# Depthwise-convolution row prefetch in two half-length buffers, interleaved PE order in the RWKV solve and chain, and smaller scratch tiles in the chain and group norm

A Trainium2 kernel in Tile, reviewed for correctness before it was run.

## The reference

~~~python
import jax, jax.numpy as jnp
from jax import lax
import numpy as np
D_MODEL = 1024
BATCH = 1
SEQ = 512
DEPTH = 1
CHUNK = 64
CONV_WIDTH = 31
CONV_DIM = D_MODEL
RWKV_DIM = D_MODEL
RWKV_HEAD = 64
RWKV_HEADS = RWKV_DIM // RWKV_HEAD
DECAY_LORA = 64
AAA_LORA = 64
GATE_LORA = 128
D_FF = 4 * D_MODEL
N_BRANCH = 2
RMS_EPS = 1e-6
LN_EPS = 1e-5
GN_EPS = 64e-5
RWKV_COLS = 3 * RWKV_DIM + DECAY_LORA + AAA_LORA + GATE_LORA
IN_COLS = 2 * CONV_DIM + RWKV_COLS + N_BRANCH * D_MODEL
kernel_name = 'hybrid_conformer_rwkv7_adaln_block'
def rms_norm(x, gain):
    xf = x.astype(jnp.float32)
    y = xf * lax.rsqrt(jnp.mean(xf * xf, axis=-1, keepdims=True) + RMS_EPS)
    return (y * gain.astype(jnp.float32)).astype(x.dtype)
def layer_norm(x, gain, bias):
    xf = x.astype(jnp.float32)
    mu = jnp.mean(xf, axis=-1, keepdims=True)
    var = jnp.mean(jnp.square(xf - mu), axis=-1, keepdims=True)
    y = (xf - mu) * lax.rsqrt(var + LN_EPS)
    return (y * gain.astype(jnp.float32) + bias.astype(jnp.float32)).astype(x.dtype)
def modulate(h, shift, scale):
    return h * (1.0 + scale[:, None, :]) + shift[:, None, :]
def conformer_conv(u, conv_w, conv_b, ln_g, ln_b, w_pw, b_pw):
    za, zb = jnp.split(u, 2, axis=-1)
    z = za * jax.nn.sigmoid(zb)
    z = lax.conv_general_dilated(
        z, conv_w[:, None, :].astype(z.dtype), window_strides=(1,),
        padding=[(CONV_WIDTH - 1, 0)],
        dimension_numbers=('NWC', 'WIO', 'NWC'),
        feature_group_count=CONV_DIM) + conv_b
    z = jax.nn.silu(layer_norm(z, ln_g, ln_b))
    return z @ w_pw + b_pw
def rwkv7_scan(r, w, k, v, a, b):
    bsz, _, h, n = r.shape
    def step(S, inp):
        r_t, w_t, k_t, v_t, a_t, b_t = inp
        Sa = jnp.einsum('bhij,bhj->bhi', S, a_t)
        S = S * w_t[:, :, None, :] + Sa[..., None] * b_t[:, :, None, :] + v_t[..., None] * k_t[:, :, None, :]
        y = jnp.einsum('bhij,bhj->bhi', S, r_t)
        return S, y
    xs = tuple(jnp.moveaxis(t, 1, 0) for t in (r, w, k, v, a, b))
    S0 = jnp.zeros((bsz, h, n, n), jnp.float32)
    _, ys = lax.scan(step, S0, xs)
    return jnp.moveaxis(ys, 0, 1)
def rwkv7_mix(u, mix, w0, w2, a0, a2, g2, k_k, k_a, r_k, gn_g, gn_b, w_o):
    bsz, t, _ = u.shape
    u_prev = jnp.pad(u, ((0, 0), (1, 0), (0, 0)))[:, :-1]
    u = u + mix * (u_prev - u)
    r, k, v, xw, xa, xg = jnp.split(
        u, [RWKV_DIM, 2 * RWKV_DIM, 3 * RWKV_DIM, 3 * RWKV_DIM + DECAY_LORA,
            3 * RWKV_DIM + DECAY_LORA + AAA_LORA], axis=-1)
    w_log = -jax.nn.softplus(-(w0 + jnp.tanh(xw) @ w2)) - 0.5
    decay = jnp.exp(-jnp.exp(w_log.astype(jnp.float32)))
    a = jax.nn.sigmoid(a0 + xa @ a2)
    g = jax.nn.sigmoid(xg) @ g2
    hs = (bsz, t, RWKV_HEADS, RWKV_HEAD)
    kk = (k * k_k).astype(jnp.float32).reshape(hs)
    kk = kk / jnp.maximum(jnp.linalg.norm(kk, axis=-1, keepdims=True), 1e-12)
    k = k * (1.0 + (a - 1.0) * k_a)
    r_h, k_h, v_h = r.reshape(hs), k.reshape(hs), v.reshape(hs)
    a_h = a.astype(jnp.float32).reshape(hs)
    y = rwkv7_scan(r_h.astype(jnp.float32), decay.reshape(hs), k_h.astype(jnp.float32),
                   v_h.astype(jnp.float32), -kk, kk * a_h)
    mu = jnp.mean(y, axis=-1, keepdims=True)
    var = jnp.mean(jnp.square(y - mu), axis=-1, keepdims=True)
    y = ((y - mu) * lax.rsqrt(var + GN_EPS)).reshape(bsz, t, RWKV_DIM)
    y = (y * gn_g.astype(jnp.float32) + gn_b.astype(jnp.float32)).astype(u.dtype)
    bonus = (jnp.sum(r_h * k_h * r_k, axis=-1, keepdims=True) * v_h).reshape(bsz, t, RWKV_DIM)
    return ((y + bonus) * g) @ w_o
def hybrid_layer(x, c, w_ada, b_ada, g_norm1, w_in, conv_w, conv_b, conv_ln_g, conv_ln_b,
                 w_conv_pw, b_conv_pw, rwkv_mix, rwkv_w0, rwkv_w2, rwkv_a0, rwkv_a2, rwkv_g2,
                 rwkv_k_k, rwkv_k_a, rwkv_r_k, rwkv_gn_g, rwkv_gn_b, w_rwkv_o, w_out,
                 g_norm2, w_ff1, w_ff2):
    mod = jax.nn.silu(c) @ w_ada + b_ada
    shift1, scale1, gate1, shift2, scale2, gate2 = jnp.split(mod, 6, axis=-1)
    h = modulate(rms_norm(x, g_norm1), shift1, scale1)
    u = h @ w_in
    u_conv, u_rwkv, u_gate = jnp.split(u, [2 * CONV_DIM, 2 * CONV_DIM + RWKV_COLS], axis=-1)
    y_conv = conformer_conv(u_conv, conv_w, conv_b, conv_ln_g, conv_ln_b, w_conv_pw, b_conv_pw)
    y_rwkv = rwkv7_mix(u_rwkv, rwkv_mix, rwkv_w0, rwkv_w2, rwkv_a0, rwkv_a2, rwkv_g2,
                       rwkv_k_k, rwkv_k_a, rwkv_r_k, rwkv_gn_g, rwkv_gn_b, w_rwkv_o)
    g_conv, g_rwkv = jnp.split(jax.nn.sigmoid(u_gate), N_BRANCH, axis=-1)
    merged = g_conv * y_conv + g_rwkv * y_rwkv
    x = x + gate1[:, None, :] * (merged @ w_out)
    h2 = modulate(rms_norm(x, g_norm2), shift2, scale2)
    ff = jnp.square(jax.nn.relu(h2 @ w_ff1)) @ w_ff2
    return x + gate2[:, None, :] * ff
def setup_inputs(seed: int = 0) -> dict:
    key = jax.random.key(seed)
    ks = iter(jax.random.split(key, 40))
    f32 = jnp.float32
    L, D = DEPTH, D_MODEL
    def nrm(shape, scale):
        return jax.random.normal(next(ks), shape, f32) * scale
    return {
        'x': nrm((BATCH, SEQ, D), 1.0),
        'c': nrm((BATCH, D), 1.0),
        'w_ada': nrm((L, D, 6 * D), 0.5 * D ** -0.5),
        'b_ada': nrm((L, 6 * D), 0.01),
        'g_norm1': 1.0 + nrm((L, D), 0.02),
        'w_in': nrm((L, D, IN_COLS), D ** -0.5),
        'conv_w': nrm((L, CONV_WIDTH, CONV_DIM), CONV_WIDTH ** -0.5),
        'conv_b': nrm((L, CONV_DIM), 0.01),
        'conv_ln_g': 1.0 + nrm((L, CONV_DIM), 0.02),
        'conv_ln_b': nrm((L, CONV_DIM), 0.01),
        'w_conv_pw': nrm((L, CONV_DIM, D), CONV_DIM ** -0.5),
        'b_conv_pw': nrm((L, D), 0.01),
        'rwkv_mix': jax.random.uniform(next(ks), (L, RWKV_COLS), f32),
        'rwkv_w0': jax.random.uniform(next(ks), (L, RWKV_DIM), f32, -6.0, 1.0),
        'rwkv_w2': nrm((L, DECAY_LORA, RWKV_DIM), 0.5 * DECAY_LORA ** -0.5),
        'rwkv_a0': nrm((L, RWKV_DIM), 0.5),
        'rwkv_a2': nrm((L, AAA_LORA, RWKV_DIM), AAA_LORA ** -0.5),
        'rwkv_g2': nrm((L, GATE_LORA, RWKV_DIM), GATE_LORA ** -0.5),
        'rwkv_k_k': 0.85 + nrm((L, RWKV_DIM), 0.05),
        'rwkv_k_a': 1.0 + nrm((L, RWKV_DIM), 0.05),
        'rwkv_r_k': nrm((L, RWKV_HEADS, RWKV_HEAD), 0.1),
        'rwkv_gn_g': 1.0 + nrm((L, RWKV_DIM), 0.02),
        'rwkv_gn_b': nrm((L, RWKV_DIM), 0.01),
        'w_rwkv_o': nrm((L, RWKV_DIM, D), RWKV_DIM ** -0.5),
        'w_out': nrm((L, D, D), D ** -0.5),
        'g_norm2': 1.0 + nrm((L, D), 0.02),
        'w_ff1': nrm((L, D, D_FF), D ** -0.5),
        'w_ff2': nrm((L, D_FF, D), D_FF ** -0.5),
        'g_final': 1.0 + nrm((D,), 0.02),
    }
def reference(x, c, w_ada, b_ada, g_norm1, w_in, conv_w, conv_b, conv_ln_g, conv_ln_b,
              w_conv_pw, b_conv_pw, rwkv_mix, rwkv_w0, rwkv_w2, rwkv_a0, rwkv_a2, rwkv_g2,
              rwkv_k_k, rwkv_k_a, rwkv_r_k, rwkv_gn_g, rwkv_gn_b, w_rwkv_o, w_out,
              g_norm2, w_ff1, w_ff2, g_final):
    for l in range(DEPTH):
        x = hybrid_layer(x, c, w_ada[l], b_ada[l], g_norm1[l], w_in[l], conv_w[l], conv_b[l],
                         conv_ln_g[l], conv_ln_b[l], w_conv_pw[l], b_conv_pw[l], rwkv_mix[l],
                         rwkv_w0[l], rwkv_w2[l], rwkv_a0[l], rwkv_a2[l], rwkv_g2[l], rwkv_k_k[l],
                         rwkv_k_a[l], rwkv_r_k[l], rwkv_gn_g[l], rwkv_gn_b[l], w_rwkv_o[l],
                         w_out[l], g_norm2[l], w_ff1[l], w_ff2[l])
    return rms_norm(x, g_final)
_first_inputs = setup_inputs
def setup_inputs(seed=0):
    import zlib
    import numpy as np
    out = dict(_first_inputs(seed))
    spreads = {}
    factors = {'b_ada': 3.737,
     'g_norm1': 8.0,
     'conv_b': 200.0,
     'conv_ln_g': 200.0,
     'conv_ln_b': 200.0,
     'b_conv_pw': 200.0,
     'rwkv_w2': 64.0,
     'rwkv_a0': 3.477,
     'rwkv_k_k': 200.0,
     'rwkv_k_a': 7.461,
     'rwkv_gn_g': 200.0,
     'rwkv_gn_b': 200.0,
     'g_norm2': 51.072,
     'g_final': 20.377,
     'conv_w': 7.179,
     'w_conv_pw': 6.041,
     'rwkv_w0': 8.0}
    for name, (base, spread) in spreads.items():
        noise = np.random.default_rng([zlib.crc32(name.encode()), seed]).standard_normal(out[name].shape)
        drawn = base * np.exp(spread * noise) if base else spread * noise
        out[name] = __import__('jax').numpy.asarray(drawn.astype(out[name].dtype))
    for name, factor in factors.items():
        out[name] = (out[name] * factor).astype(out[name].dtype)
    return out
_narrow_inputs = setup_inputs
def setup_inputs(seed=0):
    out = dict(_narrow_inputs(seed))
    wider = {'conv_ln_g': 3.76,
     'conv_ln_b': 7.1,
     'b_conv_pw': 12.0,
     'rwkv_k_k': 12.0,
     'rwkv_gn_g': 12.0,
     'rwkv_gn_b': 12.0,
     'g_final': 3.05}
    for name, times in wider.items():
        mean = out[name].mean()
        out[name] = (mean + times * (out[name] - mean)).astype(out[name].dtype)
    return out
_drawn_inputs = setup_inputs
def setup_inputs(seed=0):
    import zlib
    import numpy as np
    out = dict(_drawn_inputs(seed))
    spreads = {}
    factors = {'rwkv_gn_b': 3.303}
    for name, (base, spread) in spreads.items():
        noise = np.random.default_rng([zlib.crc32(name.encode()), seed]).standard_normal(out[name].shape)
        drawn = base * np.exp(spread * noise) if base else spread * noise
        out[name] = __import__('jax').numpy.asarray(drawn.astype(out[name].dtype))
    for name, factor in factors.items():
        out[name] = (out[name] * factor).astype(out[name].dtype)
    return out
~~~

## The kernel before

This version passed the check below.

Parts that the change does not touch are left out, as marked.

~~~python
from contextlib import ExitStack, contextmanager
import concourse.bass as bass
import concourse.tile as tile
from concourse import mybir
from concourse._compat import with_exitstack
F32 = mybir.dt.float32
F32R = mybir.dt.float32r
AF = mybir.ActivationFunctionType
ALU = mybir.AluOpType
AX = mybir.AxisListType
PSUM = bass.MemoryType.PSUM
P = 128
T = 512
D = 1024
KC = 8
C = 64
NCH = 8
TAPS = 31
TQ, TG = 4, 8
WINDOWS = ("tctcgg|g", "tctcgg|tg", "tcgc|tggg", "tggg|ggg")
FORWARD = {
    "k": (10, 10, 10, 10), "solve": (127, 153, 48, -153), "window": (0, 7, -47, -43), "chain": (-98, 348, 51, 37),
    "post": (64, 3, 0, 359), "between": (49, 49, 49, 49), "norm": (300,), "silu": (-100,), "amid": (500,),
}
PREP_AT = (0, 6)
SOLVE_AT = (1, 13, 13, 13)
NORM_AT, NORM_STEP = 63, 9
POST_AT = 5
EARLY = 2
PAD = TAPS
ZW = PAD + T
ZS = T + TQ * (TG - 1)
KAPPA = 0.6065306597126334
VEC = {}
_n = 0
for _name, _w in (
    ("c", 8), ("b_ada", 48), ("g_norm1", 8), ("conv_b", 8), ("ln_g", 8), ("ln_b", 8), ("b_pw", 8),
    ("mix", 26), ("w0", 8), ("a0", 8), ("k_k", 8), ("k_a", 8), ("r_k", 8), ("gn_g", 8), ("gn_b", 8),
    ("g_norm2", 8), ("g_final", 8), ("conv_w", 8 * TQ * TG),
):
    VEC[_name] = (_n, _w)
    _n += _w
NVEC = _n
CST = {}
_n = 0
for _name, _w in (("e4", 512), ("ident", 128), ("gmask", 128), ("blk32", 32), ("stk", 32), ("blk", 128)):
    CST[_name] = (_n, _w)
    _n += _w
NCST = _n
@with_exitstack
def tile_block(ctx: ExitStack, tc: tile.TileContext, xT, vec, cst, x0, w_ada, w_in, w2a2, g2w,
               w_pw, w_o, w_out, w_ff1, w_ff2, out):
    nc = tc.nc
    sb = ctx.enter_context(tc.tile_pool(name="sb", bufs=1))
    pools = {}
    ps = ctx.enter_context(tc.tile_pool(name="ps", bufs=1, space=PSUM))
    dve, act, pool, pe = nc.vector, nc.scalar, nc.gpsimd, nc.tensor
    cnt = [0]
    def nm(s):
        cnt[0] += 1
        return f"{s}{cnt[0]}"
    @contextmanager
    def forward(section, g=0, shift=True):
        off = FORWARD[section][g]
        if not off:
            yield
            return
        with tc.high_priority(offset=off):
            a = tc.cur_priority
            yield
            n = tc.cur_priority - a
        if shift:
            tc.cur_priority += n
    A2 = {"BK", "Pt", "s4", "X", "tm", "TT", "kk", "co", "w2t"}
    def t2k(shape=(P, T), dt=F32, tag="t2k", bufs=9):
        home = sb if tag == "t2k" else pools["A2" if tag in A2 else "A"]
        return home.tile(list(shape), dt, name=nm(tag), tag=tag, bufs=bufs)
    def b8(dt=F32, shape=(P, 4, T)):
        return sb.tile(list(shape), dt, name=nm("b8"), tag="b8", bufs=4)
    def g8(dt=F32, shape=(P, 4, T)):
        return pools["B"].tile(list(shape), dt, name=nm("g8"), tag="g8", bufs=8)
    def psum(tag, bufs, shape=(P, T), name=None):
        return ps.tile(list(shape), F32, name=nm(name or tag), tag=tag, bufs=bufs)
    def pmisc(shape=(P, T), name="misc"):
        return psum("misc", 2, shape, name)
    vt = sb.tile([P, NVEC], F32, name="vt")
    ct = sb.tile([P, NCST - P], F32, name="ct")
    def V(name, j=0, w=1):
        o = VEC[name][0] + j
# ... lines 90 to 94 left out
    ones = sb.tile([P, P], F32, name="ones")
    pool.memset(ones, 1.0)
    cmask = sb.tile([P, T], F32, name="cmask")
# ... lines 98 to 100 left out
    cols = sb.tile([P, 136], F32, name="cols")
# ... lines 102 to 110 left out
    def ada_sum(m, half, pieces, alloc, home):
        c0 = m * D + half * 512
        acc = home.tile([P, 512], F32, name=nm("asum"), tag="asum", bufs=2)
        kc, first = 0, True
        for n in pieces:
            wa = alloc(n)
            nc.sync.dma_start(wa, w_ada[kc * P:(kc + n) * P, c0:c0 + 512].rearrange("(k p) c -> p k c", p=P))
            for i in range(n):
                if first:
                    dve.tensor_scalar(acc, wa[:, i, :], csil[:, kc:kc + 1], None, ALU.mult)
                    first = False
                else:
                    dve.scalar_tensor_tensor(acc, wa[:, i, :], csil[:, kc:kc + 1], acc, ALU.mult, ALU.add)
                kc += 1
        return acc
    def ada_col(m, half, acc):
        pc, b = pmisc((P, 4)), m * 8 + half * 4
        for j in range(4):
            pe.matmul(pc[:, j:j + 1], acc[:, j * P:(j + 1) * P], ones[:, 0:1], start=True, stop=True)
        dve.tensor_tensor(ada[:, b:b + 4], pc, V("b_ada", b, 4), ALU.add)
    def rms_sum(src, ssum, kc):
        if kc == 0:
            act.activation(ssum, src, AF.Square)
        else:
            sq = sb.tile([P, T], F32, name=nm("nsq"), tag="nsq", bufs=2)
            act.activation(sq, src, AF.Square)
            dve.tensor_tensor(ssum, ssum, sq, ALU.add)
    def bcast_rows(dst, rows):
        for q in range(4):
            pe.matmul(dst[:, q * P:(q + 1) * P], e4[:, q, :], rows, start=True, stop=True)
    def rms_rows(pq, sq, start, stop):
        for q in range(4):
            pe.matmul(pq[32 * q:32 * q + 32, :], ones[:, 0:32], sq[:, q * P:(q + 1) * P], start=start, stop=stop,
                      tile_position=(0, 32 * q))
    def rms_finish(ssum, ei):
        pq = pmisc((P, P))
        rms_rows(pq, ssum, True, True)
        return rms_tail(pq, ei)
    def rms_tail(pq, ei):
        rt = sb.tile([P, P], F32, name=nm("nrm"), tag="nrm", bufs=1)
# ... lines 151 to 154 left out
        return pr
    def pair(al=None):
        t = [(al or b8)(F32R) for _ in range(2)]
        return lambda kc: t[kc // 4][:, kc % 4, :]
    last, last_low, dense_log = [None], [None], []
    def wload(src, r0, c0, own=None):
        raw = sb.tile([P, KC, P], F32, name=nm("raw"), tag="raw", bufs=2)
        nc.sync.dma_start(raw, src[r0:r0 + D, c0:c0 + P].rearrange("(k p) c -> p k c", p=P))
        wH, wL = ((own or sb).tile([P, KC, P], F32R, name=nm(n), tag="e" + n if own else n, bufs=2) for n in ("wH", "wL"))
        act.copy(wH, raw)
        last_low[0] = pool.tensor_tensor(wL, raw, wH, ALU.subtract)
        return wH, wL, raw
    def wmul(w, aH, aL):
        wH, wL, raw = w
        acc, steps = psum("mm", 3), []
        for kc in range(KC):
            steps.append(pe.matmul(acc, wH[:, kc, :], aH(kc), start=kc == 0, stop=False))
            steps.append(pe.matmul(acc, wH[:, kc, :], aL(kc), start=False, stop=False))
            steps.append(pe.matmul(acc, wL[:, kc, :], aH(kc), start=False, stop=kc == KC - 1))
        last[0] = steps[-1]
        dense_log.append(steps)
        return acc
    def dense(src, r0, c0, aH, aL):
        return wmul(wload(src, r0, c0), aH, aL)
    def after_dense():
        return tc.issue_after(last[0].ins)
    @contextmanager
    def amid(n, d=-1):
        with forward("amid", shift=False), tc.issue_after(dense_log[d][n].ins):
            yield
    def shift_mul(raw, col, eng):
        with tc.issue_after(last_low[0].ins):
            eng.tensor_tensor(raw, raw, col.unsqueeze(2).to_broadcast([P, KC, P]), ALU.mult)
        return raw
    def chunk_sum(raw):
        red = t2k((P, P))
        dve.reduce_sum(red, raw.rearrange("p k c -> p c k"), AX.X)
        return red
    def shift_col(dst, raw, col, eng):
        red = chunk_sum(shift_mul(raw, col, eng))
        with after_dense():
# ... lines 196 to 202 left out
    mid = stM.enter_context(tc.tile_pool(name="mid", bufs=1))
    st0 = ExitStack()
    start = st0.enter_context(tc.tile_pool(name="start", bufs=1))
    order = ExitStack()
    order.enter_context(tc.manual_schedule())
    xt = [start.tile([P, 4, T], F32, name=nm("xb"), tag="xb", bufs=2) for i in range(2)]
# ... lines 209 to 215 left out
    def wa_load(m, half, pieces, homes=()):
        c0, kc, r = m * D + half * 512, 0, []
        for n in pieces:
            wa = homes[kc // 4][:, kc % 4:kc % 4 + n] if homes else start.tile([P, n, 512], F32, name=nm("wa"), tag="wa", bufs=5)
# ... lines 220 to 222 left out
        return r
    def wa_sum(acc, rows, kcs, first=False):
        for kc in kcs:
            if first:
# ... lines 227 to 230 left out
    def wa_acc():
        return start.tile([P, 512], F32, name=nm("asum"), tag="asum", bufs=2)
# ... lines 233 to 239 left out
    gal = lambda dt: start.tile([P, 4, T], dt, name=nm("g8"), tag="g8", bufs=4)
    gH, gL = pair(gal), pair(gal)
    early = [D, 0, D + P, P]
    ew = [tuple((sb if n < 2 and i < 2 else start).tile([P, KC, P], dt, name=nm("ew"), tag=tag if n < 2 and i < 2 else "e" + tag,
# ... lines 244 to 246 left out
    eacc_p = [psum("mm", 3) for i in range(3)] + [psum("Y", 1)]
    def early_load(half):
        for (wH, wL, raw), c0 in zip(ew, early):
            nc.sync.dma_start(raw[:, half * 4:half * 4 + 4], w_in[half * 512:half * 512 + 512, c0:c0 + P].rearrange("(k p) c -> p k c", p=P))
    def early_high(i, half):
        k = slice(half * 4, half * 4 + 4)
        act.copy(ew[i][0][:, k], ew[i][2][:, k])
    def early_low(i, half, eng):
        wH, wL, raw = ew[i]
        k = slice(half * 4, half * 4 + 4)
# ... lines 257 to 263 left out
    def early_rows(kc):
        for i in range(4):
            early_mul(i, (kc,))
    def scale(half, pcs):
        b, o = slice(8 + half * 4, 12 + half * 4), slice(half * 4, half * 4 + 4)
        for i, pc in enumerate(pcs):
# ... lines 270 to 278 left out
    for kc in range(KC):
        sq = sb.tile([P, T], F32, name=nm("nsq"), tag="nsq", bufs=2)
# ... lines 281 to 322 left out
    early_rows(3)
    nc.sync.dma_start(vt[:, 64:], vec[:, 64:])
    w00 = wa_load(0, 0, (2, 2, 2, 2))
    w01 = wa_load(0, 1, (2, 2, 2, 2), [b8(), b8()])
# ... lines 327 to 331 left out
    for kc in range(6):
        act.activation(w00[kc], w00[kc], AF.Copy, scale=csil[:, kc:kc + 1])
        if kc:
            pool.tensor_tensor(s00, s00 if kc > 1 else w00[0], w00[kc], ALU.add)
    dve.tensor_scalar(mix1, V("mix", 0, 26), -1.0, 1.0, ALU.mult, ALU.add)
    dve.tensor_scalar(ka1, V("k_a", 0, 8), -1.0, 1.0, ALU.mult, ALU.add)
    wa_sum(s01, w01, range(KC), True)
    wa_sum(s00, w00, (6, 7))
    eacc, zs = [], {}
    nc.sync.dma_start(ct[:, 512:], cst[:, 512:NCST - P])
    blk = start.tile([P, P], F32, name="blk")
    nc.sync.dma_start(blk, cst[:, NCST - P:])
    R0 = 2 * D
    pc = pmisc((P, 8))
    for i in range(4):
# ... lines 347 to 350 left out
        if i % 2:
            zs[i // 2] = mid.tile([P, ZW], F32, name=nm("z"), tag="z", bufs=2)
            pool.memset(zs[i // 2][:, 0:PAD], 0.0)
            ea = zs[i // 2][:, PAD:]
        else:
            ea = t2k()
        eacc.append(ea)
        if i < 3:
            act.copy(ea, eacc_p[i])
        if i < 2:
            lw = [] if i == 0 else lw
            lw.append(wload(w_in, 0, R0 + 3 * D + i * P, own=start if i else None))
    dve.tensor_tensor(ada[:, 0:8], pc, V("b_ada", 0, 8), ALU.add)
    hH, hL = pair(), pair()
    lacc = [psum("mm", 3) for i in range(2)]
    rows = []
    def h_row(kc):
        t = t2k()
        if kc % 2:
            act.activation(t, x0f(kc), AF.Identity, scale=G1[:, kc:kc + 1], bias=ada[:, kc:kc + 1])
        else:
            dve.tensor_scalar(t, x0f(kc), G1[:, kc:kc + 1], ada[:, kc:kc + 1], ALU.mult, ALU.add)
        rows.append(t)
    def low_rank_mul(i, kc):
        acc, (wH, wL, raw) = lacc[i], lw[i]
        pe.matmul(acc, wH[:, kc, :], hH(kc), start=kc == 0, stop=False)
        pe.matmul(acc, wL[:, kc, :], hH(kc), start=False, stop=False)
        last[0] = pe.matmul(acc, wH[:, kc, :], hL(kc), start=False, stop=kc == KC - 1)
    h_row(0)
    h_row(1)
    for kc in range(KC):
        act.copy(hH(kc), rows[kc])
        if kc + 2 < KC:
            h_row(kc + 2)
        dve.tensor_tensor(hL(kc), rows[kc], hH(kc), ALU.subtract)
        low_rank_mul(0, kc)
        if kc < 5:
            low_rank_mul(1, kc)
        if kc == 2:
            act.copy(eacc[3], eacc_p[3])
    for kc in range(5, KC):
        low_rank_mul(1, kc)
    order.close()
    blkr = mid.tile([P, P], F32R, name="blkr")
    act.copy(blkr, blk)
    csum = mid.tile([P, T], F32, name="csum")
    dram = ctx.enter_context(tc.tile_pool(name="dram", bufs=1, space=bass.MemoryType.DRAM))
    conv_d = [dram.tile([P, T], F32, name=f"conv{j}", tag=f"conv{j}") for j in range(KC)]
    z_d = [dram.tile([P, ZW], F32, name=f"z{j}", tag=f"z{j}") for j in range(KC)]
    def conv_out(p, z):
        nc.sync.dma_start(z_d[p], z)
    xwa = t2k()
    sgx = mid.tile([P, T], F32, name="sgx")
    shifted(lacc[0], xwa, 24)
    act.activation(xwa[0:64, :], xwa[0:64, :], AF.Tanh)
    XW, XA = (mid.tile([P, T], F32R, name=n) for n in ("XW", "XA"))
    low = t2k()
    act.copy(XW[0:64], xwa[0:64])
    act.copy(XA[64:128], xwa[64:128])
    dve.tensor_tensor(low[0:64], xwa[0:64], XW[0:64], ALU.subtract)
    dve.tensor_tensor(low[64:128], xwa[64:128], XA[64:128], ALU.subtract)
    act.copy(XW[64:128], low[0:64])
    act.copy(XA[0:64], low[64:128])
    shifted(lacc[1], sgx, 25)
    act.activation(sgx, sgx, AF.Sigmoid)
    pcol = pmisc((P, 4), "pcol")
    for i in range(4):
# ... lines 418 to 420 left out
    for p in range(2):
        act.activation(eacc[2 * p], eacc[2 * p], AF.Sigmoid, bias=ecol[:, 2 * p:2 * p + 1])
        za = eacc[2 * p + 1]
        dve.scalar_tensor_tensor(za, za, ecol[:, 2 * p + 1:2 * p + 2], eacc[2 * p], ALU.add, ALU.mult)
        conv_out(p, zs[p])
    st0.close()
    def conv_in(p):
        acc_b = w_in_block(D + p * P)
        sz = t2k(tag="cv", bufs=2)
        act.activation(sz, acc_b, AF.Sigmoid)
        z = mid.tile([P, ZW], F32, name=nm("z"), tag="z", bufs=2)
        pool.memset(z[:, 0:PAD], 0.0)
        acc_a = w_in_block(p * P)
        dve.tensor_tensor(z[:, PAD:], acc_a, sz, ALU.mult)
        return z
    def conv_rows(p):
        zr = pools["A2"].tile([P, 4, ZS], F32, name=nm("zr"), tag="zr", bufs=1)
        src = z_d[p].rearrange("(q c) x -> c q x", c=32)
        for j in range(TQ):
            nc.sync.dma_start(zr[32 * j:32 * j + 32], src[:, :, j:j + ZS])
        wd = sb.tile([P, 4, TG, 32], F32, name=nm("raw"), tag="raw", bufs=2)
        w = V("conv_w", p * TQ * TG, TQ * TG).rearrange("p (q g) -> p q g", g=TG)
        for q in range(4):
            dve.tensor_tensor(wd[:, q], stk.unsqueeze(1).to_broadcast([P, TG, 32]), w[:, q].unsqueeze(2).to_broadcast([P, TG, 32]), ALU.mult)
        return zr, wd
    def conv_taps(p):
        zr, wd = conv_rows(p)
        acc, steps = psum("mm", 3), []
        for g in range(TG):
            for q in range(4):
                steps.append(pe.matmul(acc[32 * q:32 * q + 32], wd[:, q, g], zr[:, q, TQ * g:TQ * g + T], start=g == 0, stop=g == TG - 1,
                                       tile_position=(0, 32 * q)))
        last[0] = steps[-1]
        o = csum if p == 0 else sb.tile([P, T], F32, name=nm("nsq"), tag="nsq", bufs=2)
        act.activation(o, acc, AF.Identity, bias=V("conv_b", p))
        nc.sync.dma_start(conv_d[p], o)
        if p:
            pool.tensor_tensor(csum, csum, o, ALU.add)
    NB = 2
    yo_d = [dram.tile([P, T], F32, name=f"yo{j}", tag=f"yo{j}") for j in range(KC)]
    vb_d = [dram.tile([P, T], F32, name=f"vb{j}", tag=f"vb{j}") for j in range(KC)]
    def r3(ap):
        return ap.rearrange("p (c t) -> p c t", t=C)
    def atile(tag, shape, bufs=1):
        return pools["A2" if tag in A2 else "A"].tile(list(shape), F32, name=nm(tag), tag=tag, bufs=bufs)
    class Grp:
        pass
    def group_k(g):
        G = Grp()
# ... lines 470 to 472 left out
        def low_rank(p):
            w2t = pools["A2"].tile([P, 2, P], F32, name=nm("w2t"), tag="w2t", bufs=1)
            nc.sync.dma_start(w2t, w2a2[:, :, p * P:(p + 1) * P])
            w2H = pools["A2"].tile([P, 2, P], F32R, name=nm("w2H"), tag="w2H", bufs=1)
            w2L = pools["A2"].tile([P, P], F32R, name=nm("w2L"), tag="w2L", bufs=1)
            act.copy(w2H, w2t)
            for i in range(2):
                o = slice(64 * i, 64 * i + 64)
                dve.tensor_tensor(w2L[o], w2t[o, i], w2H[o, i], ALU.subtract)
            with after_dense():
                pw, pa = pmisc(name="pw"), pmisc(name="pa")
                for i, (dst, X) in enumerate(((pw, XW), (pa, XA))):
                    o = slice(64 * i, 64 * i + 64)
                    pe.matmul(dst, w2H[:, i], X, start=True, stop=False)
                    pe.matmul(dst, w2L[o], X[o], start=False, stop=True)
            sg = t2k()
            act.activation(sg, pw, AF.Sigmoid, bias=V("w0", p))
            a = t2k()
            act.activation(a, pa, AF.Sigmoid, bias=V("a0", p))
            G.sg.append(sg)
            G.a.append(a)
        for b, p in enumerate(blocks):
            k = t2k(tag="kk", bufs=2)
            shifted(w_in_block(R0 + D + p * P), k, 8 + p)
            G.k.append(k)
            low_rank(p)
        for b, p in enumerate(blocks):
            sq = t2k()
            act.activation(sq, G.k[b], AF.Square, scale=V("k_k", p))
            with after_dense():
                for q in range(4):
                    pe.matmul(pss[32 * q:32 * q + 32, b, :], blk32, sq[:, q * P:(q + 1) * P], start=True, stop=True,
                              tile_position=(0, 32 * q))
        rn = t2k((P, NB, P), tag="rn", bufs=1)
        G.sqrt = act.activation(rn, pss, AF.Sqrt)
        dve.tensor_scalar(rn, rn, 1e-12, None, ALU.max)
        dve.reciprocal(rn, rn)
        G.rn = rn
        return G
    def group_prep(g, G):
        blocks = [g * NB + b for b in range(NB)]
        G.AR = atile("AR", (P, NB, NCH, 2 * C))
        G.UV = atile("UV", (P, NB, NCH, 2, C))
        G.bkT = atile("bkT", (P, NB, NCH, 2, C))
        G.G = atile("G", (P, NB, 2, NCH, P))
        G.PC = atile("PC", (P, NB, NCH), 2)
        Pts, Pis, BKs, kps = [], [], [], []
        for b, p in enumerate(blocks):
            cum = G.sg[b]
            dve.tensor_tensor_scan(cum, cmask, cum, 0.0, ALU.mult, ALU.add)
            Pt = atile("Pt", (P, NCH, C + 1), 2)
            pool.memset(Pt[:, :, 0:1], 1.0)
            with tc.issue_after(G.sqrt.ins):
# ... lines 526 to 528 left out
            with tc.issue_after(G.sqrt.ins):
                act.activation(Pi, cum, AF.Exp, scale=KAPPA)
            Pts.append(Pt)
            Pis.append(Pi)
        def decay_k(b, p):
            k, a = G.k[b], G.a[b]
# ... lines 535 to 540 left out
            BK = atile("BK", (P, NCH, 3 * C), 2)
# ... lines 542 to 562 left out
        def products(b, p, r, v):
            BK = BKs[b]
            for cq in range(2):
                pt = pmisc((P, 4, 2, C), "bkt")
                for i in range(4):
                    pe.transpose(pt[:, i].rearrange("p e t -> p (e t)"), BK[:, cq * 4 + i, 0:2 * C], ident)
                cs = slice(cq * 4, cq * 4 + 4)
                act.copy(G.bkT[:, b, cs, 0, :], pt[:, :, 0, :])
                act.copy(G.bkT[0:64, b, cs, 1, :], pt[64:128, :, 1, :])
# ... lines 572 to 584 left out
            pool.tensor_tensor(rL, r, rH, ALU.subtract)
            G.bonus.append((rH, rL, v))
            pv = pmisc((P, 4, 2, C), "pv")
            for i in range(4):
# ... lines 589 to 592 left out
        rs, vs, G.bonus = [], [], []
        rs.append(load_r(0, blocks[0]))
        decay_k(0, blocks[0])
        mul_r(0, blocks[0], rs[0])
        vs.append(load_v(0, blocks[0]))
        decay_k(1, blocks[1])
        rs.append(load_r(1, blocks[1]))
        mul_r(1, blocks[1], rs[1])
        vs.append(load_v(1, blocks[1]))
        with amid(PREP_AT[0]):
            products(0, blocks[0], rs[0], vs[0])
        with (amid(PREP_AT[1]) if g < 2 else after_dense()):
            products(1, blocks[1], rs[1], vs[1])
        with after_dense():
            group_bonus(g, G, 0)
    def group_bonus(g, G, b):
        rH, rL, v = G.bonus[b]
        pb = pmisc(name="bonus")
        pe.matmul(pb, blkr, rH, start=True, stop=False)
        pe.matmul(pb, blkr, rL, start=False, stop=True)
        dve.tensor_tensor(v, pb, v, ALU.mult)
        nc.sync.dma_start(vb_d[g * NB + b], v)
    def group_solve(G):
        U = NB * NCH
        AD = atile("s4", (P, 2, NB, NCH, 32), 2)
# ... lines 618 to 621 left out
        AT = atile("s4", (P, 32, 32), 2)
        dve.transpose(AT, AD.rearrange("p h b c t -> p t (h b c)"))
        X = atile("X", (P, 32, 16))
        nc.sync.dma_start(X, x0.rearrange("p (t c) -> p t c", c=16))
        tmp = atile("tm", (P, 144))
        for s in range(31):
            n, w = 31 - s, s // 2 + 1
            tv = tmp[:, 0:n * w].rearrange("p (t c) -> p t c", c=w)
            dve.tensor_tensor(tv, AT[:, s + 1:32, s].unsqueeze(2).to_broadcast([P, n, w]),
                              X[:, s, 0:w].unsqueeze(1).to_broadcast([P, n, w]), ALU.mult)
            dve.tensor_tensor(X[:, s + 1:32, 0:w], X[:, s + 1:32, 0:w], tv, ALU.add)
        Xf = atile("s4", (P, 32, 16, 2), 2)
        act.copy(Xf[:, :, :, 0], X)
        dve.stream_shuffle(Xf[:, :, :, 1], X, [(i + 16) % 32 for i in range(32)])
        Xv = Xf.rearrange("p t c h -> p t (c h)")
        T1 = atile("s4", (P, 32, 32), 2)
        dve.transpose(T1.rearrange("p u c -> p c u"), Xv.rearrange("p t c -> p c t"))
        TT = atile("TT", (P, 32, 32))
        G.solved = dve.transpose(TT.rearrange("p u t -> p t u"), Xv)
        for q in range(4):
            d, e = q % 2, 1 - q // 2
            act.copy(G.G[32 * q:32 * q + 32, :, e, :, 32 * d:32 * d + 32],
                     TT[32 * q:32 * q + 32, 0:U, :].rearrange("p (b c) t -> p b c t", b=NB))
        G.T1, G.TT = T1, TT
    def group_solve2(G):
        U = NB * NCH
        T1, TT = G.T1, G.TT
        W = atile("s4", (P, U, 32), 2)
        pw = pmisc((P, U, 32), "sW")
        px = pmisc((P, NB, NCH, 32), "sX")
        for lo in (0, 64):
            e = 1 - lo // 64
            for u in range(U):
                pe.matmul(pw[lo + 32:lo + 64, u, :], G.G[lo:lo + 32, u // NCH, e, u % NCH, 32:64], T1[lo:lo + 32, u, :],
                          start=True, stop=True, tile_position=(lo, lo + 32))
            act.copy(W[lo + 32:lo + 64], pw[lo + 32:lo + 64])
            for u in range(U):
                pe.matmul(px[lo:lo + 32, u // NCH, u % NCH, :], W[lo + 32:lo + 64, u, :], TT[lo + 32:lo + 64, u, :],
                          start=True, stop=True, tile_position=(lo + 32, lo))
            act.copy(G.G[lo:lo + 32, :, e, :, 32:64], px[lo:lo + 32])
    def group_chain(G):
        Y = atile("Yt", (P, NCH // 2, NB, 2, C))
        S = None
        heads = [(b, e) for b in range(NB) for e in range(2)]
        for c in range(NCH):
            pf = psum("ch", 2, (P, NB, C))
            for b, e in heads:
                lo, ot = 64 * e, 64 * (1 - e)
                if S is not None:
                    pe.matmul(pf[ot:ot + 64, b, :], G.AR[lo:lo + 64, b, c, 0:C], S[lo:lo + 64, b, :],
                              start=True, stop=False)
                pe.matmul(pf[ot:ot + 64, b, :], G.G[lo:lo + 64, b, e, c, 0:C], G.UV[lo:lo + 64, b, c, e, :],
                          start=S is None, stop=True)
            Fs = atile("F", (P, NB, C), 2)
            act.copy(Fs, pf)
            pu = psum("ch", 2, (P, NB, C))
            for b, e in heads:
                ot = 64 * (1 - e)
                pe.matmul(pu[ot:ot + 64, b, :], G.G[ot:ot + 64, b, e, c, 0:C], Fs[ot:ot + 64, b, :],
                          start=True, stop=True)
            act.copy(G.UV[64:128, :, c, 0, :], pu[64:128])
            dve.tensor_copy(G.UV[0:64, :, c, 1, :], pu[0:64])
            if c < NCH - 1:
                pn = psum("ch", 2, (P, NB, C))
                for b, e in heads:
                    lo = 64 * e
                    pe.matmul(pn[lo:lo + 64, b, :], G.bkT[:, b, c, e, :], G.UV[:, b, c, e, :], start=True, stop=True)
                Sn = atile("S", (P, NB, C), 2)
                pcb = G.PC[:, :, c].unsqueeze(2).to_broadcast([P, NB, C])
                if S is None:
                    dve.tensor_tensor(Sn, pn, pcb, ALU.mult)
                else:
                    sp = atile("sp", (P, NB, C))
                    dve.tensor_tensor(sp, pn, S, ALU.add)
                    dve.tensor_tensor(Sn, sp, pcb, ALU.mult)
            if c % 2 == 1:
                py = psum("Y", 1, (P, NB, 2, C))
                for b in range(NB):
                    for cc in (c - 1, c):
                        o = py[64 * (cc % 2):64 * (cc % 2) + 64, b]
                        if cc:
                            pe.matmul(o, G.AR[:, b, cc, C:2 * C], Sd[cc % 3][:, b], start=True, stop=False)
                        for e in range(2):
                            pe.matmul(o[:, e, :], G.G[:, b, e, cc, C:2 * C], G.UV[:, b, cc, e, :], start=not cc, stop=not cc or e == 1)
                act.copy(Y[:, c // 2], py)
            if c < NCH - 1:
                S = Sn
                for e in range(2):
                    act.copy(Sd[(c + 1) % 3][64 * e:64 * e + 64, :, e, :], S[64 * e:64 * e + 64])
        return Y
    def group_post(g, G, Y):
        N = NCH * NB
        Yv = Y.rearrange("p c b e i -> p (c b e) i")
        st = atile("st", (P, 4, N))
        dve.reduce_sum(st[:, 0, :], Yv, AX.X)
        dve.tensor_scalar(st[:, 0, :], st[:, 0, :], 1.0 / C, None, ALU.mult)
        dve.tensor_tensor(Yv, Yv, st[:, 0, :].unsqueeze(2).to_broadcast([P, N, C]), ALU.subtract)
        sq = atile("sq", (P, N, C))
        act.activation(sq, Yv, AF.Square)
        dve.reduce_sum(st[:, 1, :], sq, AX.X)
        act.activation(st[:, 2, :], st[:, 1, :], AF.Sqrt, scale=1.0 / C, bias=eps[:, 2:3])
        dve.reciprocal(st[:, 3, :], st[:, 2, :])
        dve.tensor_tensor(Yv, Yv, st[:, 3, :].unsqueeze(2).to_broadcast([P, N, C]), ALU.mult)
        for b in range(NB):
            p = g * NB + b
            o = t2k(tag="vb", bufs=2)
            nc.sync.dma_start(o, vb_d[p])
            G.vb.append(o)
            pt = pmisc(name="post")
            for c in range(NCH // 2):
                pe.transpose(pt[:, c * P:(c + 1) * P], Y[:, c, b].rearrange("p e i -> p (e i)"), ident)
            dve.scalar_tensor_tensor(o, pt, V("gn_g", p), o, ALU.mult, ALU.add)
            g2t = sb.tile([P, P], F32, name=nm("nrm"), tag="nrm", bufs=1)
            nc.sync.dma_start(g2t, g2w[:, p * P:(p + 1) * P])
            pg = pmisc(name="g2")
            pe.matmul(pg, g2t, sgx, start=True, stop=True)
            dve.scalar_tensor_tensor(o, o, V("gn_b", p), pg, ALU.add, ALU.mult)
            if g < 3:
                nc.sync.dma_start(yo_d[p], o)
    stA, stA2 = ExitStack(), ExitStack()
    pools["A"] = stA.enter_context(tc.tile_pool(name="rwkv", bufs=1))
    pools["A2"] = stA2.enter_context(tc.tile_pool(name="rwkv2", bufs=1))
    GT0 = R0 + 3 * D + 2 * P
    gate_d = [dram.tile([P, T], F32, name=f"gate{j}", tag=f"gate{j}") for j in range(16)]
    def gate_in(j):
        t = t2k(tag="cv", bufs=2)
        act.activation(t, w_in_block(GT0 + j * P), AF.Sigmoid)
        nc.sync.dma_start(gate_d[j], t)
    def gate_out(j):
        t = t2k()
        nc.sync.dma_start(t, gate_d[j])
        return t
    def window(items):
        for kind in items:
            if kind == "g":
                gate_in(next(blocks_g))
                continue
            if kind == "t":
                conv_taps(next(blocks_t))
                continue
            j = next(blocks_c)
            conv_out(j, conv_in(j))
    blocks_c, blocks_g, blocks_t = iter(range(2, 8)), iter(range(16)), iter(range(8))
    Sd = [pools["A"].tile([P, NB, 2, C], F32, name=f"Sd{i}") for i in range(3)]
    for t in Sd:
        pool.memset(t, 0.0)
    with forward("k", 0):
        G = group_k(0)
    group_prep(0, G)
    for g in range(4):
        with forward("solve", g):
            group_solve(G)
        win = WINDOWS[g].split("|")
        lnb = 4 if g == 3 else 1
        for i in range(lnb):
            with forward("window", g):
                window(win[0][i:i + 1])
            if i == 0:
                with after_dense():
                    group_bonus(g, G, 1)
        if g == 3:
            with forward("norm"):
                steps = sum(dense_log[-3:], [])
                pm = pmisc(name="mean")
                pe.matmul(pm, ones, csum, start=True, stop=True)
# ... lines 787 to 790 left out
                for j in range(KC):
                    ct8.append(t2k())
                    nc.sync.dma_start(ct8[j], conv_d[j])
                for j in range(KC):
                    t = ct8[j]
                    pool.tensor_tensor(t, t, mean, ALU.subtract)
                    sq = sb.tile([P, T], F32, name=nm("nsq"), tag="nsq", bufs=2)
                    act.activation(sq, t, AF.Square)
                    with tc.issue_after(steps[min(NORM_AT + j * NORM_STEP, len(steps) - 1)].ins):
                        rms_rows(pq, sq, j == 0, j == KC - 1)
                plr = sb.tile([P, T], F32, name=nm("nsq"), tag="nsq", bufs=2)
                act.copy(plr, rms_tail(pq, 1))
        with forward("window", g):
            window(win[0][lnb:])
        with amid(SOLVE_AT[g]):
            group_solve2(G)
        if g == 3:
            stA2.close()
        with forward("chain", g):
            Y = group_chain(G)
        if g == 3:
            break
        with forward("between", g):
            window(win[1])
        with forward("k", g + 1):
            Gn = group_k(g + 1)
        group_prep(g + 1, Gn)
        with forward("post", g):
            group_post(g, G, Y)
        G = Gn
    window(win[1])
    stC = ExitStack()
    cpool = stC.enter_context(tc.tile_pool(name="convh", bufs=1))
    cal = lambda dt: cpool.tile([P, 4, T], dt, name=nm("c8"), tag="c8", bufs=4)
    cH, cL = pair(cal), pair(cal)
    with forward("silu"):
        for j in range(KC):
            t = ct8[j]
# ... lines 829 to 832 left out
    adac = lambda n: cpool.tile([P, n, 512], F32, name=nm("adac"), tag="adac", bufs=2)
    for j in range(KC):
# ... lines 835 to 837 left out
        acc = dense(w_pw, 0, j * P, cH, cL)
        dve.scalar_tensor_tensor(gt, acc, V("b_pw", j), gt, ALU.add, ALU.mult)
        nc.sync.dma_start(gate_d[j], gt)
        if j in (0, 2):
            if j == 0:
                sums = []
            sums.append(ada_sum(2, j // 2, (1,) * 8, adac, cpool))
        if j == 4:
            with after_dense():
                for half in range(2):
                    ada_col(2, half, sums[half])
            s40 = ada_sum(4, 0, (1,) * 8, adac, cpool)
        if j == 7:
# ... lines 851 to 853 left out
    for j in range(KC):
        if j < 6:
            t = t2k()
            nc.sync.dma_start(t, yo_d[j])
        else:
            t = G.vb[j - 6]
# ... lines 860 to 864 left out
    pools["B"] = ctx.enter_context(tc.tile_pool(name="late", bufs=1))
    adan = lambda n: pools["B"].tile([P, n, 512], F32, name=nm("adaw"), tag="adaw", bufs=2)
    mH, mL = pair(g8), pair(g8)
    x1t = [pools["B"].tile([P, 4, T], F32, name=nm("x1"), tag="x1", bufs=2) for i in range(2)]
# ... lines 869 to 889 left out
    for j in range(KC):
# ... lines 891 to 897 left out
        if j == 3:
# ... lines 899 to 902 left out
            for f in range(EARLY):
                raw = pools["B"].tile([P, KC, P], F32, name=nm("kraw"), tag="kraw", bufs=EARLY)
                nc.sync.dma_start(raw, w_ff1[:, f * P:(f + 1) * P].rearrange("(k p) c -> p k c", p=P))
                reds.append(shift_mul(raw, ada[:, 24:32], pool))
    rH, rL = pair(g8), pair(g8)
    def relu2(f, src, bias=None):
        t = t2k()
        if bias is None:
# ... lines 911 to 964 left out
    for half in range(2):
# ... lines 966 to 972 left out
        sq = sb.tile([P, 256], F32, name=nm("nsq"), tag="nsq", bufs=2)
# ... lines 974 to 979 left out
        rt = sb.tile([P, 64], F32, name=nm("nrm"), tag="nrm", bufs=1)
# ... lines 981 to 993 left out
_INS = ["xT", "vec", "cst", "x0", "w_ada", "w_in", "w2a2", "g2w", "w_pw", "w_o", "w_out", "w_ff1", "w_ff2"]
# ... lines 995 to 1011 left out
def _layout(inputs):
# ... lines 1013 to 1015 left out
    I = {k: np.asarray(v) for k, v in inputs.items()}
# ... lines 1017 to 1031 left out
def kernel(**inputs):
# ... lines 1033 to 1038 left out
    for name in _INS:
        a = np.ascontiguousarray(laid[name])
        arrays[f"in_{name}_dram"] = a
        args.append(nc.dram_tensor(f"in_{name}_dram", a.shape, mybir.dt.from_np(a.dtype), kind="ExternalInput").ap())
    args.append(nc.dram_tensor("out_0_dram", (D, T), F32, kind="ExternalOutput").ap())
# ... lines 1044 to 1048 left out
~~~

## The change

The change loads the shifted rows and diagonal weights of the next convolution block ahead of its use. Rows come in two half-sequence tiles, and `rows_of`, `written` and `done` track which block is ready. The weight tile moves out of the shared `raw` slots, so it no longer competes with dense weight loads. In the triangular solve and the chain's output step, independent matmuls are interleaved so that neighbouring instructions use different parts of the PE array. Space for the new tiles comes from dropping the chain's `sp` tile and from running the group norm's squares through two ordinary `t2k` tiles.

~~~diff
--- before.py
+++ after.py
@@ -19,18 +19,19 @@
 TQ, TG = 4, 8
 WINDOWS = ("tctcgg|g", "tctcgg|tg", "tcgc|tggg", "tggg|ggg")
 FORWARD = {
     "k": (10, 10, 10, 10), "solve": (127, 153, 48, -153), "window": (0, 7, -47, -43), "chain": (-98, 348, 51, 37),
-    "post": (64, 3, 0, 359), "between": (49, 49, 49, 49), "norm": (300,), "silu": (-100,), "amid": (500,),
+    "post": (64, 3, 0, 359), "between": (49, 49, 49, 49), "norm": (300,), "silu": (-100,), "amid": (500,), "rows": (300,),
 }
 PREP_AT = (0, 6)
 SOLVE_AT = (1, 13, 13, 13)
 NORM_AT, NORM_STEP = 63, 9
 POST_AT = 5
 EARLY = 2
 PAD = TAPS
 ZW = PAD + T
-ZS = T + TQ * (TG - 1)
+TH = T // 2
+ZS = TH + TQ * (TG - 1)
 KAPPA = 0.6065306597126334
 VEC = {}
 _n = 0
 for _name, _w in (
@@ -70,8 +71,9 @@
             yield
             n = tc.cur_priority - a
         if shift:
             tc.cur_priority += n
+    rows_of, written, done = [None], [0], [0]
     A2 = {"BK", "Pt", "s4", "X", "tm", "TT", "kk", "co", "w2t"}
     def t2k(shape=(P, T), dt=F32, tag="t2k", bufs=9):
         home = sb if tag == "t2k" else pools["A2" if tag in A2 else "A"]
         return home.tile(list(shape), dt, name=nm(tag), tag=tag, bufs=bufs)
@@ -398,8 +400,9 @@
     conv_d = [dram.tile([P, T], F32, name=f"conv{j}", tag=f"conv{j}") for j in range(KC)]
     z_d = [dram.tile([P, ZW], F32, name=f"z{j}", tag=f"z{j}") for j in range(KC)]
     def conv_out(p, z):
         nc.sync.dma_start(z_d[p], z)
+        written[0] = p + 1
     xwa = t2k()
     sgx = mid.tile([P, T], F32, name="sgx")
     shifted(lacc[0], xwa, 24)
     act.activation(xwa[0:64, :], xwa[0:64, :], AF.Tanh)
@@ -433,25 +436,34 @@
         acc_a = w_in_block(p * P)
         dve.tensor_tensor(z[:, PAD:], acc_a, sz, ALU.mult)
         return z
     def conv_rows(p):
-        zr = pools["A2"].tile([P, 4, ZS], F32, name=nm("zr"), tag="zr", bufs=1)
-        src = z_d[p].rearrange("(q c) x -> c q x", c=32)
-        for j in range(TQ):
-            nc.sync.dma_start(zr[32 * j:32 * j + 32], src[:, :, j:j + ZS])
-        wd = sb.tile([P, 4, TG, 32], F32, name=nm("raw"), tag="raw", bufs=2)
+        src, zr = z_d[p].rearrange("(q c) x -> c q x", c=32), []
+        for half in range(2):
+            zr.append(pools["A2"].tile([P, 4, ZS], F32, name=nm("zr"), tag="zr", bufs=2))
+            for j in range(TQ):
+                o = j + half * TH
+                nc.sync.dma_start(zr[half][32 * j:32 * j + 32], src[:, :, o:o + ZS])
+        wd = pools["A2"].tile([P, 4, TG, 32], F32, name=nm("wd"), tag="wd", bufs=1)
         w = V("conv_w", p * TQ * TG, TQ * TG).rearrange("p (q g) -> p q g", g=TG)
         for q in range(4):
             dve.tensor_tensor(wd[:, q], stk.unsqueeze(1).to_broadcast([P, TG, 32]), w[:, q].unsqueeze(2).to_broadcast([P, TG, 32]), ALU.mult)
         return zr, wd
+    def next_rows(p):
+        if rows_of[0] is None and p < written[0]:
+            with forward("rows", shift=False):
+                rows_of[0] = conv_rows(p)
     def conv_taps(p):
-        zr, wd = conv_rows(p)
-        acc, steps = psum("mm", 3), []
-        for g in range(TG):
-            for q in range(4):
-                steps.append(pe.matmul(acc[32 * q:32 * q + 32], wd[:, q, g], zr[:, q, TQ * g:TQ * g + T], start=g == 0, stop=g == TG - 1,
-                                       tile_position=(0, 32 * q)))
-        last[0] = steps[-1]
+        zr, wd = rows_of[0]
+        acc = psum("mm", 3)
+        for half in range(2):
+            o = slice(half * TH, half * TH + TH)
+            for g in range(TG):
+                for q in range(4):
+                    last[0] = pe.matmul(acc[32 * q:32 * q + 32, o], wd[:, q, g], zr[half][:, q, TQ * g:TQ * g + TH], start=g == 0,
+                                        stop=g == TG - 1, tile_position=(0, 32 * q))
+        rows_of[0], done[0] = None, p + 1
+        next_rows(p + 1)
         o = csum if p == 0 else sb.tile([P, T], F32, name=nm("nsq"), tag="nsq", bufs=2)
         act.activation(o, acc, AF.Identity, bias=V("conv_b", p))
         nc.sync.dma_start(conv_d[p], o)
         if p:
@@ -648,17 +660,20 @@
         T1, TT = G.T1, G.TT
         W = atile("s4", (P, U, 32), 2)
         pw = pmisc((P, U, 32), "sW")
         px = pmisc((P, NB, NCH, 32), "sX")
-        for lo in (0, 64):
-            e = 1 - lo // 64
-            for u in range(U):
+        los = ((0, 1), (64, 0))
+        for u in range(U):
+            for lo, e in los:
                 pe.matmul(pw[lo + 32:lo + 64, u, :], G.G[lo:lo + 32, u // NCH, e, u % NCH, 32:64], T1[lo:lo + 32, u, :],
                           start=True, stop=True, tile_position=(lo, lo + 32))
+        for lo, e in los:
             act.copy(W[lo + 32:lo + 64], pw[lo + 32:lo + 64])
-            for u in range(U):
+        for u in range(U):
+            for lo, e in los:
                 pe.matmul(px[lo:lo + 32, u // NCH, u % NCH, :], W[lo + 32:lo + 64, u, :], TT[lo + 32:lo + 64, u, :],
                           start=True, stop=True, tile_position=(lo + 32, lo))
+        for lo, e in los:
             act.copy(G.G[lo:lo + 32, :, e, :, 32:64], px[lo:lo + 32])
     def group_chain(G):
         Y = atile("Yt", (P, NCH // 2, NB, 2, C))
         S = None
@@ -690,19 +705,19 @@
                 pcb = G.PC[:, :, c].unsqueeze(2).to_broadcast([P, NB, C])
                 if S is None:
                     dve.tensor_tensor(Sn, pn, pcb, ALU.mult)
                 else:
-                    sp = atile("sp", (P, NB, C))
-                    dve.tensor_tensor(sp, pn, S, ALU.add)
-                    dve.tensor_tensor(Sn, sp, pcb, ALU.mult)
+                    dve.tensor_tensor(Sn, pn, S, ALU.add)
+                    dve.tensor_tensor(Sn, Sn, pcb, ALU.mult)
             if c % 2 == 1:
                 py = psum("Y", 1, (P, NB, 2, C))
                 for b in range(NB):
-                    for cc in (c - 1, c):
-                        o = py[64 * (cc % 2):64 * (cc % 2) + 64, b]
+                    os = [(cc, py[64 * (cc % 2):64 * (cc % 2) + 64, b]) for cc in (c - 1, c)]
+                    for cc, o in os:
                         if cc:
                             pe.matmul(o, G.AR[:, b, cc, C:2 * C], Sd[cc % 3][:, b], start=True, stop=False)
-                        for e in range(2):
+                    for e in range(2):
+                        for cc, o in os:
                             pe.matmul(o[:, e, :], G.G[:, b, e, cc, C:2 * C], G.UV[:, b, cc, e, :], start=not cc, stop=not cc or e == 1)
                 act.copy(Y[:, c // 2], py)
             if c < NCH - 1:
                 S = Sn
@@ -715,11 +730,12 @@
         st = atile("st", (P, 4, N))
         dve.reduce_sum(st[:, 0, :], Yv, AX.X)
         dve.tensor_scalar(st[:, 0, :], st[:, 0, :], 1.0 / C, None, ALU.mult)
         dve.tensor_tensor(Yv, Yv, st[:, 0, :].unsqueeze(2).to_broadcast([P, N, C]), ALU.subtract)
-        sq = atile("sq", (P, N, C))
-        act.activation(sq, Yv, AF.Square)
-        dve.reduce_sum(st[:, 1, :], sq, AX.X)
+        for i in range(0, N, N // 2):
+            sq = t2k((P, N // 2, C))
+            act.activation(sq, Yv[:, i:i + N // 2], AF.Square)
+            dve.reduce_sum(st[:, 1, i:i + N // 2], sq, AX.X)
         act.activation(st[:, 2, :], st[:, 1, :], AF.Sqrt, scale=1.0 / C, bias=eps[:, 2:3])
         dve.reciprocal(st[:, 3, :], st[:, 2, :])
         dve.tensor_tensor(Yv, Yv, st[:, 3, :].unsqueeze(2).to_broadcast([P, N, C]), ALU.mult)
         for b in range(NB):
@@ -756,16 +772,18 @@
             if kind == "g":
                 gate_in(next(blocks_g))
                 continue
             if kind == "t":
-                conv_taps(next(blocks_t))
+                conv_taps(done[0])
                 continue
             j = next(blocks_c)
             conv_out(j, conv_in(j))
-    blocks_c, blocks_g, blocks_t = iter(range(2, 8)), iter(range(16)), iter(range(8))
+            next_rows(done[0])
+    blocks_c, blocks_g = iter(range(2, 8)), iter(range(16))
     Sd = [pools["A"].tile([P, NB, 2, C], F32, name=f"Sd{i}") for i in range(3)]
     for t in Sd:
         pool.memset(t, 0.0)
+    next_rows(0)
     with forward("k", 0):
         G = group_k(0)
     group_prep(0, G)
     for g in range(4):
~~~

## The check

The check is the build for the chip, then a run in the instruction-level simulator with its race detector on. The run must end, and the outputs must be finite and agree with the reference within bounds. The ways it can end:

A. it passes
B. a data race: two accesses to the same memory (SBUF, PSUM or DRAM) that nothing orders, a PSUM bank conflict among them
C. a semaphore race: a wait that different increments can meet, or an increment or clear that is not ordered with a wait and can change what the wait sees
D. deadlock or hang: instructions wait on each other for ever, whether the build finds the cycle, the simulator stops, or the run times out
E. NaN or inf turns up in an output or on the way
F. wrong values: finite, but they differ from the reference by more than the check allows
G. a read of memory that was never written or still holds another tile's data, or an access out of bounds
H. the build refuses the kernel: no space, an operand or instruction that the hardware rules do not allow, or a check of the builder such as low-precision accumulation
I. the chip stops the program with an error

## The review, before the run

**SBUF space.** `zr` was 4·540·4 = 8640 bytes per partition. It is now two slots of 4·284·4 = 4544, so 9088 in all. `wd` adds 4·8·32·4 = 4096 to the `A2` pool, a rise of 4544. Pool `A` loses `sp` (512) and `sq` (4096), a fall of 4608. The sum while both pools are open drops by 64 bytes. This is tight but no larger than a layout that fitted. After `stA2.close()` only the smaller `A` remains under `convh`.

**Prefetch state, trip by trip.** The two early `conv_out` calls leave `written` at 2, so `next_rows(0)` loads block 0.
- Group 0 runs taps 0 and 1, and blocks 2 and 3 are written. Rows 1 and 2 are fetched on time.
- Group 1 runs taps 2, 3 and 4, each with rows already fetched.
- In group 2, after tap 5, `done` is 6 and `written` is 6, so nothing is fetched. The next `c` sets `written` to 7, and `next_rows(done[0])` fetches rows 6. Tap 6 then fetches rows 7.
- Group 3 runs tap 7, and `next_rows(8)` does nothing.

There are eight `t` and six `c` in all, and `rows_of[0]` is never `None` in `conv_taps`. Tap 7 is emitted before `stA2.close()`.

**Half-row indices.** The largest source end is 3 + 256 + 284 = 543, which equals `ZW`. The largest read is 28 + 256 = 284, which equals `ZS`. Output column 256·half + t reads z at j + 256·half + 4g + t, as before.

**PSUM written-bits in the taps.** Both halves share one bank. The second half's `start` clears the bits of the first half's columns, but that half has finished accumulating and its data stays. The PSUM page of the Trainium skill says `first_mm` clears bits and not data. `bcast_rows` already relies on this.

**Reuse of `zr` and `wd`.** `next_rows(p + 1)` comes after all taps of p in the code. The new tiles therefore wait for those matmuls through slot release. The `z_d` write precedes each read and is a tracked tile.

**`group_solve2`.** `los` keeps e = 1 for lo = 0 and e = 0 for lo = 64. `pw` writes quadrants 1 and 3, and `px` writes quadrants 0 and 2. Each matmul is its own group. The copy into `G.G[..., 32:64]` follows every `pw` read of that region. Alternating row tiles into different quadrants of one bank is already done by `pf` and `pu` in the chain.

**`py` order.** For each b, the chunk c-1 group sits in partitions 0–63 and the chunk c group in 64–127. Two groups are open at once, but in different quadrants. Chunk 0 keeps `start=True` for each e on disjoint columns with no accumulation. When b = 1 clears bits, b = 0 is complete.

**In-place `Sn`.** The add reads `S` from the other slot of two. The multiply is elementwise in place on the same engine, and Tile orders it. The slot taken belonged to the state two chunks back, whose readers are all earlier.

**`sq` in `t2k`.** This place deserves the least trust, because it joins a nine-slot tag whose first writes follow code order.
- Groups 0–2: the squares wait for the next group's prep tiles. Of those, only the second block's bonus operands should outlive the post in code order, at most about three. Neither prep nor that bonus needs the post's result.
- Group 3: `ct8` holds eight slots. `group_post` must come after the loop's `break`, in lines not shown, and the visible flow puts the `silu` loop that drains `ct8` first. Gate tiles need no result of the post. This may delay work, but no cycle appears.
- Shape: 8·64 fp32 is 2048 bytes, the slot size. Slices 0:8 and 8:16 cover all of `st[:, 1]`.

**Numerics.** Terms and accumulation order per output are unchanged.

Chances: A 89%, B 2%, C 1%, D 3%, E 0.5%, F 1.5%, G 1%, H 1.5%, I 0.5%.

Forecast: A

## The result

The version passed the check. It also gave the right result on a Trainium2 chip.

## An earlier try

An earlier version of this change produced NaN or inf:

~~~text
NonfiniteError: z6_562 has 36352 nan elements, 100%
~~~

From that version to this one:

~~~diff
--- before.py
+++ after.py
@@ -66,19 +66,19 @@
         if not off:
             yield
             return
         with tc.high_priority(offset=off):
             a = tc.cur_priority
             yield
             n = tc.cur_priority - a
         if shift:
             tc.cur_priority += n
-    rows_of = [None]
+    rows_of, written, done = [None], [0], [0]
     A2 = {"BK", "Pt", "s4", "X", "tm", "TT", "kk", "co", "w2t"}
     def t2k(shape=(P, T), dt=F32, tag="t2k", bufs=9):
         home = sb if tag == "t2k" else pools["A2" if tag in A2 else "A"]
         return home.tile(list(shape), dt, name=nm(tag), tag=tag, bufs=bufs)
     def b8(dt=F32, shape=(P, 4, T)):
         return sb.tile(list(shape), dt, name=nm("b8"), tag="b8", bufs=4)
     def g8(dt=F32, shape=(P, 4, T)):
         return pools["B"].tile(list(shape), dt, name=nm("g8"), tag="g8", bufs=8)
     def psum(tag, bufs, shape=(P, T), name=None):
@@ -395,18 +395,19 @@
     order.close()
     blkr = mid.tile([P, P], F32R, name="blkr")
     act.copy(blkr, blk)
     csum = mid.tile([P, T], F32, name="csum")
     dram = ctx.enter_context(tc.tile_pool(name="dram", bufs=1, space=bass.MemoryType.DRAM))
     conv_d = [dram.tile([P, T], F32, name=f"conv{j}", tag=f"conv{j}") for j in range(KC)]
     z_d = [dram.tile([P, ZW], F32, name=f"z{j}", tag=f"z{j}") for j in range(KC)]
     def conv_out(p, z):
         nc.sync.dma_start(z_d[p], z)
+        written[0] = p + 1
     xwa = t2k()
     sgx = mid.tile([P, T], F32, name="sgx")
     shifted(lacc[0], xwa, 24)
     act.activation(xwa[0:64, :], xwa[0:64, :], AF.Tanh)
     XW, XA = (mid.tile([P, T], F32R, name=n) for n in ("XW", "XA"))
     low = t2k()
     act.copy(XW[0:64], xwa[0:64])
     act.copy(XA[64:128], xwa[64:128])
     dve.tensor_tensor(low[0:64], xwa[0:64], XW[0:64], ALU.subtract)
@@ -441,30 +442,33 @@
             zr.append(pools["A2"].tile([P, 4, ZS], F32, name=nm("zr"), tag="zr", bufs=2))
             for j in range(TQ):
                 o = j + half * TH
                 nc.sync.dma_start(zr[half][32 * j:32 * j + 32], src[:, :, o:o + ZS])
         wd = pools["A2"].tile([P, 4, TG, 32], F32, name=nm("wd"), tag="wd", bufs=1)
         w = V("conv_w", p * TQ * TG, TQ * TG).rearrange("p (q g) -> p q g", g=TG)
         for q in range(4):
             dve.tensor_tensor(wd[:, q], stk.unsqueeze(1).to_broadcast([P, TG, 32]), w[:, q].unsqueeze(2).to_broadcast([P, TG, 32]), ALU.mult)
         return zr, wd
+    def next_rows(p):
+        if rows_of[0] is None and p < written[0]:
+            with forward("rows", shift=False):
+                rows_of[0] = conv_rows(p)
     def conv_taps(p):
         zr, wd = rows_of[0]
         acc = psum("mm", 3)
         for half in range(2):
             o = slice(half * TH, half * TH + TH)
             for g in range(TG):
                 for q in range(4):
                     last[0] = pe.matmul(acc[32 * q:32 * q + 32, o], wd[:, q, g], zr[half][:, q, TQ * g:TQ * g + TH], start=g == 0,
                                         stop=g == TG - 1, tile_position=(0, 32 * q))
-        if p + 1 < KC:
-            with forward("rows", shift=False):
-                rows_of[0] = conv_rows(p + 1)
+        rows_of[0], done[0] = None, p + 1
+        next_rows(p + 1)
         o = csum if p == 0 else sb.tile([P, T], F32, name=nm("nsq"), tag="nsq", bufs=2)
         act.activation(o, acc, AF.Identity, bias=V("conv_b", p))
         nc.sync.dma_start(conv_d[p], o)
         if p:
             pool.tensor_tensor(csum, csum, o, ALU.add)
     NB = 2
     yo_d = [dram.tile([P, T], F32, name=f"yo{j}", tag=f"yo{j}") for j in range(KC)]
     vb_d = [dram.tile([P, T], F32, name=f"vb{j}", tag=f"vb{j}") for j in range(KC)]
     def r3(ap):
@@ -763,27 +767,28 @@
         t = t2k()
         nc.sync.dma_start(t, gate_d[j])
         return t
     def window(items):
         for kind in items:
             if kind == "g":
                 gate_in(next(blocks_g))
                 continue
             if kind == "t":
-                conv_taps(next(blocks_t))
+                conv_taps(done[0])
                 continue
             j = next(blocks_c)
             conv_out(j, conv_in(j))
-    blocks_c, blocks_g, blocks_t = iter(range(2, 8)), iter(range(16)), iter(range(8))
+            next_rows(done[0])
+    blocks_c, blocks_g = iter(range(2, 8)), iter(range(16))
     Sd = [pools["A"].tile([P, NB, 2, C], F32, name=f"Sd{i}") for i in range(3)]
     for t in Sd:
         pool.memset(t, 0.0)
-    rows_of[0] = conv_rows(0)
+    next_rows(0)
     with forward("k", 0):
         G = group_k(0)
     group_prep(0, G)
     for g in range(4):
         with forward("solve", g):
             group_solve(G)
         win = WINDOWS[g].split("|")
         lnb = 4 if g == 3 else 1
         for i in range(lnb):
~~~

## Why

**The prefetch reads only a block whose write comes earlier in code order.** The guard is `if rows_of[0] is None and p < written[0]:`, and `written[0] = p + 1` follows the DMA into `z_d[p]` in `conv_out`. Tile orders a read after a write that was traced before it. Where the read is traced first, there is no earlier write for it to wait for.

The earlier try shows this. Its `conv_taps` fetched under `if p + 1 < KC:` alone.
- Groups 0 and 1 run "tctcgg|g" and "tctcgg|tg". Taps 0 to 4 therefore come with blocks 2 to 5 written in time for each fetch.
- Group 2 is "tcgc|tggg". Tap 5 comes first and asked for block 6 before the following `c` had written it.

The tool named that block: `z6_562 has 36352 nan elements, 100%`. The count fits one row load, since 32·4·284 = 36352. Any of the block's eight loads has that size, so the count does not say which one stopped the run. `with forward("rows", shift=False):` changes priority and could not repair a read traced too early.

In the passing version, tap 5 sets `done` to 6 while `written` is 6, so `next_rows(6)` does nothing. The next `c` sets `written` to 7, and the `next_rows(done[0])` after it fetches block 6. The same call after the second `c` of that window finds `rows_of[0]` filled and leaves it alone. Without the call in the `c` branch, tap 6 would unpack `None` while the kernel is being built (not run).

**Slot reuse.** `rows_of[0], done[0] = None, p + 1` and the next fetch stand after all taps of p. The two `zr` slots and the one `wd` slot are taken again only behind the matmuls that read them, through slot release.

**Half-length indices.** The last load ends at 3 + 256 + 284 = 543 = `ZW`. The last tap reads to 28 + 256 = 284 = `ZS`. A load offset `o = j` without `half * TH` in `conv_rows` would give finite wrong values in the second half (not run).

**Two halves in one bank.** The second half's `start=g == 0` clears bits over the bank in the quadrant it writes and leaves data, and the first half has already had its last `g` step. On a chip, moving the `half` loop inside `g` would clear the first half's bits between its `g` steps 0 and 1, and lose the `g = 0` term (not run).

**Output step `py`.** The two groups open together lie in partitions 0–63 and 64–127, so neither clears the other's bits. Interleaving over `b` would open two groups in the same quadrants of one bank. On a chip, the later `start` would then make the earlier group overwrite its partial sum (not run).

**Solve.** `los = ((0, 1), (64, 0))` matches the old `e = 1 - lo // 64`. Every `pw` read of `G.G[..., 32:64]` precedes the copy that overwrites it.

**Space and `t2k`.** `A2` grows by 4544 bytes per partition and `A` shrinks by 4608, so the sum falls by 64. The squares fit the 2048-byte slots.

**Not settled.** Lines that allocate `t2k` tiles are left out, so it is the runs, not the printed code, that show that the nine slots suffice in every group. No run isolates the solve, `py`, `Sn` or `sq` edits. The earlier try already carried them but stopped at block 6.

## On a chip

The result states that this version also gave the right result on a Trainium2 chip, so little is left open for the run reported. The PSUM page of the Trainium skill says that one group clearing another's written-bits raises no error on silicon, so an output comparison is what covers the reordered matmuls there.

## The review in hindsight

The forecast was right. The step that decided it was the trip-by-trip count of `t` and `c` against `written` and `done`. In particular it found "after tap 5, `done` is 6 and `written` is 6, so nothing is fetched", with the fetch made up after the next `c`. That is the one place in the four windows where the block after a tap's own is not yet written, and the earlier try failed there.

The review treated this as one check among several and put its least trust in `sq` in `t2k`. Neither result points to a fault there. Its argument for that place leaned on lines left out, and it said so for group 3. For groups 0 to 2 the figure "at most about three" was an estimate and not a count from printed lines. The pass bears out the conclusion but not that number.

The remaining steps (index bounds, the bank shared by two halves, quadrants in `py`, the 64-byte space sum) agree with the printed code.

## What to carry to other kernels

When a load is moved ahead of its use, check for every trip that the write of its source comes earlier in code order, because automatic ordering and priorities do not cover a read traced before the write. Write out the schedule strings item by item: in the earlier try the first five taps' fetches were sound and the sixth was not. When matmul groups are interleaved, check that groups open together lie in different banks or quadrants, since a `start` clears the bits of the whole bank in the quadrants it writes.
